# A change to a kernel

A Trainium2 kernel in raw Bass. Each change is traced through the code before it is run; then its result is given, and at the end why.

## The inputs

From the reference program:

~~~python
D_MODEL = 1024
BATCH = 1
SEQ = 512
DEPTH = 1
N_MIXERS = 2
N_META = 16
FOX_HEADS = 16
FOX_HEAD_DIM = D_MODEL // FOX_HEADS
FOX_Q_BLOCK = 128
HGRN_EXPAND = 128
HGRN_HEADS = D_MODEL // HGRN_EXPAND
HGRN_DK = HGRN_EXPAND
HGRN_DV = D_MODEL // HGRN_HEADS
HGRN_CHUNK = 64
FFN_HIDDEN = -(-8 * D_MODEL // (3 * 256)) * 256
N_FOX = (DEPTH + N_MIXERS - 1) // N_MIXERS
N_HGRN = DEPTH // N_MIXERS
EPS = 1e-6
CHUNK = 64
D_CONV = D_MODEL
CONV_K = 31
SSM_EXPAND = 2
D_INNER = SSM_EXPAND * D_MODEL
SSM_HEADDIM = 64
SSM_HEADS = D_INNER // SSM_HEADDIM
SSM_GROUPS = 4
SSM_HPG = SSM_HEADS // SSM_GROUPS
SSM_STATE = 128
SSM_CONV_K = 4
N_BRANCHES = 2
IN_GLU = 2 * D_CONV
IN_Z = D_INNER
IN_XBC = D_INNER + 2 * SSM_GROUPS * SSM_STATE
IN_DT = SSM_HEADS
IN_GATE = N_BRANCHES * D_MODEL
D_IN_PROJ = IN_GLU + IN_Z + IN_XBC + IN_DT + IN_GATE
MOE_GROUPS = 8
MOE_EXPERTS_PER_GROUP = 8
N_EXPERTS = MOE_GROUPS * MOE_EXPERTS_PER_GROUP
MOE_TOP_K = 2
D_FF_EXPERT = D_MODEL // 2
def setup_inputs(seed=0):
    out = dict(first_inputs(seed))
    for name, value in second_inputs(seed + 1).items():
        if name != "x":
            out[name + "_2"] = value
    return out
def setup_inputs(seed=0):
    import zlib
    import numpy as np
    out = dict(_drawn_inputs(seed))
    spreads = {}
    factors = {'attn_norm': 6.557,
     'ffn_norm': 3.544,
     'fox_q_norm': 8.0,
     'fox_k_norm': 8.0,
     'b_ada_2': 2.958,
     'norm1_g_2': 7.913,
     'cv_dw_b_2': 8.0,
     'cv_ln_g_2': 8.0,
     'cv_ln_b_2': 8.0,
     'ssm_conv_b_2': 8.0,
     'd_skip_2': 168.803,
     'ssm_norm_g_2': 8.0,
     'norm2_g_2': 6.317,
     'b_grp_2': 8.0,
     'b_er_2': 8.0,
     'final_g_2': 23.86}
    for name, (base, spread) in spreads.items():
        noise = np.random.default_rng([zlib.crc32(name.encode()), seed]).standard_normal(out[name].shape)
        drawn = base * np.exp(spread * noise) if base else spread * noise
        out[name] = jnp.asarray(drawn.astype(out[name].dtype))
    for name, factor in factors.items():
        out[name] = (out[name] * factor).astype(out[name].dtype)
    return out
~~~

## The kernel

This version passes the check below. Parts that the changes do not touch are left out, as marked.

~~~python
from collections import namedtuple
from contextlib import ExitStack
import numpy as np
import concourse.bass as bass
from concourse import mybir
F32 = mybir.dt.float32
U32 = mybir.dt.uint32
I32 = mybir.dt.int32
F32R = mybir.dt.float32r
ALU = mybir.AluOpType
ACT = mybir.ActivationFunctionType
AX = mybir.AxisListType.X
# ... lines 13 to 18 left out
NE = 64
# ... lines 20 to 22 left out
WC = 4096
CONST_COLS = [("ident", 128), ("ones", 128), ("bones", 128), ("ustrict", 128), ("cmask", 128), ("smask", 128),
              ("iota8", 8), ("iota64", 64), ("tok", 4), ("eps", 1), ("sel4", 1), ("sel16", 16), ("half", 1), ("val", 8), ("one_eps", 2), ("eps2", 1)]
PARAM_COLS = [("attn_norm", 8), ("ffn_norm", 8), ("final_norm", 8), ("qg", 1), ("kg", 1), ("bf", 1), ("norm1", 8),
              ("cvw", 248), ("cvb", 8), ("lng", 8), ("lnb", 8), ("scw", 96), ("scb", 24), ("dtb", 1), ("alog", 1),
              ("dsk", 16), ("sng", 16), ("norm2", 8), ("norm2r", 8), ("mod2r", 16), ("c", 8), ("bada", 48), ("rb", 72), ("wf", 128), ("wdt", 256)]
PARTS_AT = [(4224, 4096), (25984, 4096), (8448, 4224), (17792, 4096), (8320, 4096), (12416, 6144), (18560, 6144), (0, 4096), (4096, 4096), (8192, 4096), (12528, 4096), (12288, 4096), (28672, 4096), (16384, 4096), (24576, 4096)]
def offsets(cols):
    out, at = {}, 0
    for name, n in cols:
        out[name] = (at, n)
        at += n
    return out, at
CO, CN = offsets(CONST_COLS)
PO, PN = offsets(PARAM_COLS)
NG = 6
HALVES = [(0, 12), (12, 10)]
SEGL = [(0, 512), (512, 16)]
SEGT = [(0, 512)]
DMA_SEMS = ["const", "in0", "in1", "in2", "in3", "param", "ol", "c_d", "nck0", "nck1", "w0", "w1", "w2", "w3", "m0", "m1", "m2", "m3", "m4",
            "spill", "sgs0", "sgs1", "yspill", "ysp0", "ysp1", "y01", "ymix", "sgb", "x2b", "rw", "n2d0", "n2d1", "scat",
            "xg0", "xg1", "yo0", "yo1", "g2", "g2b", "acs_d", "ab0", "ab1", "ab2", "out"]
SEMS = ["sq", "sq_used", "dg", "lo_p", "lo_d", "hn", "hnm", "hn_hi", "sc", "gr_hi", "gr_lo", "gr_used",
# ... lines 46 to 52 stand in the diff
Split = namedtuple("Split", "hi lo ready")
Gran = namedtuple("Gran", "load cols nk raw_at")
Load = namedtuple("Load", "parts slot value")
class Banks:
    def __init__(self, ps, full, free):
        self.ps, self.full, self.free = ps, full, free
        self.turn, self.count, self.uses = 0, [0] * 8, {}
    def take(self, *key, bank=None, skip=()):
        if bank is None:
            while self.turn % 8 in skip:
                self.turn += 1
            bank = self.turn % 8
            self.turn += 1
        assert key not in self.uses, key
        self.uses[key] = Use(bank, self.count[bank], self.full[bank], self.free[bank], self.ps[:, bank, :])
        self.count[bank] += 1
    def __call__(self, *key):
        return self.uses[key]
class Once:
    def __init__(self, engine):
        self.engine, self.seen = engine, {}
    def wait_ge(self, sem, value):
        if self.seen.get(id(sem), 0) < value:
            self.seen[id(sem)] = value
            self.engine.wait_ge(sem, value)
class Count:
    def __init__(self, sem):
        self.sem, self.n = sem, 0
    def next(self):
        self.n += 1
        return self.sem
# ... lines 84 to 106 left out
    before, after = (sum(n for at, n in GATE_STEPS.items() if at < end) // 8 for end in (m, m + 1))
    return AHEAD + after - 1 if after > before else None
def conv_tiles(q):
    out = [(what, nt) for nt in (2 * q, 2 * q + 1) for what in ("ua", "ub")]
    return out + [(what, nt) for what in ("xbc", "cg") for nt in (2 * q, 2 * q + 1)]
def state_tiles():
    out = []
    for g in range(4):
        z = [("z", 4 * g + i) for i in range(4)]
        x = [("xbc", 12 + 4 * g + j) for j in range(4)] if g < 3 else [("eg", nt) for nt in range(NG, 8)]
        out += z[0:3] + x[0:2] + z[3:4] + x[2:4]
    return out
def bank_table(ps):
# ... lines 120 to 142 left out
        for tt in range(4):
# ... lines 144 to 155 left out
    ps.before = list(ps.count)
# ... lines 157 to 164 left out
    ps.turn = 0
# ... lines 166 to 190 left out
    for q in range(4):
        for what, nt in conv_tiles(q):
            t(what, nt, skip=taps)
# ... lines 194 to 199 left out
    for tt in range(4):
        t("bt", tt, skip=held)
    t("eg", 0, skip=held)
    t("eg", 1, skip=held)
    t("acc", skip=held)
    for nt in range(2, NG):
        t("eg", nt, skip=held)
# ... lines 207 to 219 left out
    for g in range(4):
# ... lines 221 to 236 left out
        t(*(("xbc", n) if g < 3 else ("eg", NG)))
# ... lines 238 to 243 left out
        t(*(("xbc", n + 1) if g < 3 else ("eg", NG + 1)))
# ... lines 245 to 263 left out
    for tt in range(4):
# ... lines 265 to 277 left out
    t("list")
    t("ov")
    def gather(q):
        t("mx", q, 0)
        t("mx", q, 1)
    gather(0)
    for n in range(NE + 2):
        if n < NE:
            if n % 2 == 0 and n + 2 < NE:
                gather(n // 2 + 1)
            if n < NE - 1:
                t("mh", n)
        if 1 <= n <= NE:
            t("mt", n - 1)
        if n == NE - 2:
            t("mh", NE - 1)
        if n >= 2:
            t("my", n - 2)
def weight_table(a, RG, RR, wf, wdt, sem):
    loads, grans, filled = [], [], [0, 0]
    def load(*parts):
        slot = len(loads) % 2
        ap = RG[:, slot * WC:(slot + 1) * WC]
        out = []
        for off, (nk, n), src in parts:
            out.append((ap[:, off:off + nk * n].rearrange("p (k n) -> p k n", k=nk), src))
        filled[slot] += 16 * (len(out) if loads else 2)
        loads.append(Load(out, sem[f"w{slot}"], filled[slot]))
# ... lines 306 to 362 left out
    for q in range(4):
        for half in range(2):
            tiles(*[at[what] + 128 * nt for what, nt in conv_tiles(q)[4 * half:4 * half + 4]])
# ... lines 366 to 377 left out
    by_tile.update(zip([("eg", nt) for nt in range(NG, 8)], held(tiles, *[8224 + 128 * nt for nt in range(NG, 8)])))
# ... lines 379 to 391 left out
def granule_uses(ps, gr_used):
# ... lines 393 to 406 left out
    for what in ("q", "g", "op"):
        for nt in range(8):
            whole(what, nt)
# ... lines 410 to 421 left out
    for nt in range(NG):
        whole("eg", nt)
# ... lines 424 to 437 left out
def build_program(nc, a):
    with ExitStack() as ctx:
        sem = {n: ctx.enter_context(nc.semaphore(n)) for n in DMA_SEMS + SEMS}
        osem = {n: ctx.enter_context(nc.semaphore("o_" + n)) for n in LOOP_SEMS}
        full = [ctx.enter_context(nc.semaphore(f"full{b}")) for b in range(8)]
# ... lines 443 to 449 left out
        A = ctx.enter_context(nc.sbuf_tensor("arena", [128, 32768], F32))
        RG = ctx.enter_context(nc.sbuf_tensor("ring", [128, 4 * WC], F32))
        CS = ctx.enter_context(nc.sbuf_tensor("consts_sb", [128, CN], F32))
        PR = ctx.enter_context(nc.sbuf_tensor("params_sb", [128, PN], F32))
        SCR = ctx.enter_context(nc.sbuf_tensor("scr", [128, 1640], F32))
        CBM = ctx.enter_context(nc.sbuf_tensor("cbm", [128, 512], F32))
        ST = ctx.enter_context(nc.sbuf_tensor("stat", [128, 16], F32))
        PS = ctx.enter_context(nc.psum_tensor("ps", [128, 8, 512], F32))
        RR = parts["ring_r"]
        PSF = PS[:, :, :].rearrange("p a b -> p (a b)")
        ps = Banks(PS, full, free)
# ... lines 461 to 477 left out
        def cols(x, a_):
            return x.rearrange("p (a b) -> p a b", a=a_)
# ... lines 480 to 541 left out
        gmax, gidx, emax, eidx, eg, el8 = (view(9088 + o, 4, 8) for o in (0, 32, 64, 96, 128, 200))
        s1, s2, gp, tmp1, tmp2 = (view(9248 + 4 * i, 4, 1) for i in (0, 1, 2, 5, 6))
# ... lines 544 to 547 left out
        KEEP = CBM[:, 0:64]
        WK = [cols(KEEP[:, 4 * i:4 * i + 4], 4) for i in range(2)]
# ... lines 550 to 570 left out
        G2, FG = SCR[:, 0:512], A[:, 11264:12288]
        SS = KEEP[:, 16:20]
        Y = [[A[:, 12288 + 2048 * tt + 1024 * i:12288 + 2048 * tt + 1024 * (i + 1)] for i in range(2)] for tt in range(4)]
        OUT = [A[:, 20480 + 1024 * tt:20480 + 1024 * (tt + 1)] for tt in range(4)]
# ... lines 575 to 626 left out
            return [(sem["adv"], n + 1)]
        def pv_done(m):
            if m % 4 == 3:
                u = ps("o", m // 4)
                return u.full, u.n + 1
            return sem["pv"], m + 1 - (m + 1) // 4
        ring9 = [(RG[:, i * WC:(i + 1) * WC], sem[f"w{i}"]) for i in range(4)] + [(A[:, 12288 + WC * i:12288 + WC * (i + 1)], sem[f"m{i}"]) for i in range(5)]
        if len(loads) % 2:
            ring9[0], ring9[1] = ring9[1], ring9[0]
        ring9 = [ring9[i] for i in (0, 1, 4, 8, 6, 3, 2, 5, 7)]
        before9 = [[ld.value for ld in loads if ld.slot is s] for _, s in ring9]
        before9 = [max(x) if x else 0 for x in before9]
        use_order = []
        for n in range(NE + 2):
            if n < NE - 1:
                use_order += [("w1", n), ("w3", n)]
            if n == NE - 2:
                use_order += [("w1", NE - 1), ("w3", NE - 1)]
            if n >= 2:
                use_order.append(("w2", n - 2))
        turn_of = {key: i for i, key in enumerate(use_order)}
        def matrix(*key):
# ... lines 649 to 654 stand in the diff
        XH = [Split(hidH, hidL, lambda k, k0=k0: (sem["hid_lo"], k0 + k + 1)) for k0, _ in HALVES]
        X1 = Split(n1H, n1L, lambda k: lows["n1", k])
        XC = Split(cvH, cvL, lambda k: lows["ln", k])
        XM = Split(mH, mL, lambda k: (sem["m_lo"], k + 1))
        def x_ready(p):
            if p < 4:
                u = ps("xbc", 8 + p)
                return u.free, u.n + 1
            return sem["xs"], p - 3
        def y_ready(k):
            return lows["y", k - 8 if k >= 8 else 8 + k]
        XY = [Split(yH[i], yL[i], lambda k, i=i: y_ready(8 * i + k)) for i in range(2)]
        def pe(e):
            w = Once(e)
            t_next = [0]
            def granule():
                t = t_next[0]
                t_next[0] += 1
                w.wait_ge(sem["gr_lo"], t + 1)
                return t, GH[t], GL[t]
            def tile(out, X, use, k0=0, first=True, last=True, between={}):
                t, wh, wl = granule()
# ... lines 677 to 748 left out
            def meta(u, ld, raw):
                w.wait_ge(loads[ld].slot, loads[ld].value)
# ... lines 751 to 789 left out
            w.wait_ge(sem["param"], 16)
# ... lines 791 to 963 left out
            whole("eg", 0, X=X1)
            whole("eg", 1, X=X1)
# ... lines 966 to 973 left out
            for nt in range(2, NG):
                whole("eg", nt, X=X1)
# ... lines 976 to 1022 left out
            for g in range(4):
# ... lines 1024 to 1047 left out
                whole(*(("xbc", n) if g < 3 else ("eg", NG)), X=X1)
# ... lines 1049 to 1053 left out
                whole(*(("xbc", n + 1) if g < 3 else ("eg", NG + 1)), X=X1)
# ... lines 1055 to 1091 left out
            def logits(k):
                w.wait_ge(sem["rwg"], 1)
# ... lines 1094 to 1131 left out
            w.wait_ge(sem["ohs"], 1)
# ... lines 1133 to 1136 left out
            fill(4, "list")
            u = ps("list")
            w.wait_ge(u.free, u.n)
            w.wait_ge(sem["asn"], 2)
            for i in range(2):
                w.wait_ge(sem["seat"], i + 1)
                for tt in range(4):
                    for hh in range(2):
                        m = e.matmul(u.ap[64 * hh:64 * hh + 64, 0:NE], SEAT[:, i, tt, :], ASN[i][:, tt, :], start=i == 0 and tt == 0, stop=i == 1 and tt == 3)
            m.then_inc(u.full, 1)
            u = ps("ov")
            w.wait_ge(sem["kp"], 1)
            w.wait_ge(u.free, u.n)
            e.matmul(u.ap[0:1, 0:OVER], KEEP[:, 24:25], ident[:, 0:OVER], start=True, stop=True).then_inc(u.full, 1)
            def rows(q):
                i = q % 2
                w.wait_ge(sem[f"xg{i}"], 16 * (q // 2 + 1))
                for half in range(2):
                    u = ps("mx", q, half)
# ... lines 1156 to 1160 left out
            def hidden(ex):
                q, s = divmod(ex, 2)
                w1, s1_, n1_ = matrix("w1", ex)
                w3, s3_, n3_ = matrix("w3", ex)
                u = ps("mh", ex)
                w.wait_ge(u.free, u.n)
                w.wait_ge(s1_, n1_)
                for k in range(8):
                    w.wait_ge(ps("mx", q, k // 4).free, ps("mx", q, k // 4).n + 1)
                    x = XT[q % 2][:, k, 64 * s:64 * s + 64]
                    e.matmul(u.ap[0:64], x, cols(w1, 8)[:, k, :], start=k == 0, stop=k == 7)
                    w.wait_ge(s3_, n3_)
                    m = e.matmul(u.ap[64:128], x, cols(w3, 8)[:, k, :], start=k == 0, stop=k == 7)
                m.then_inc(u.full, 1)
            def turn(ex):
                u, uh = ps("mt", ex), ps("mh", ex)
                w.wait_ge(uh.free, uh.n + 1)
                w.wait_ge(u.free, u.n)
                for j in range(4):
                    m = e.transpose(u.ap[:, j * 128:(j + 1) * 128], H13[ex % 2][:, j * 128:(j + 1) * 128], ident)
                m.then_inc(u.full, 1)
            def result(ex):
                w2, s2_, n2_ = matrix("w2", ex)
                u, ut = ps("my", ex), ps("mt", ex)
                w.wait_ge(s2_, n2_)
# ... lines 1186 to 1191 stand in the diff
            rows(0)
            for n in range(NE + 2):
                if n < NE:
                    if n % 2 == 0 and n + 2 < NE:
                        rows(n // 2 + 1)
                    if n < NE - 1:
                        hidden(n)
                if 1 <= n <= NE:
                    turn(n - 1)
                if n == NE - 2:
                    hidden(NE - 1)
                if n >= 2:
                    result(n - 2)
            def block(at, done):
                loop_wait(e, osem["gather"], done * 16)
                for k in range(8):
                    m = e.transpose(PS[:, 0, k * BLK:(k + 1) * BLK], OXG[:, k * 128:(k + 1) * 128], C("ident", 0, BLK)[:, 0:BLK])
                m.then_inc(osem["xt"], 1)
                loop_wait(e, osem["xtc"], done)
                loop_wait(e, osem["load"], done * 96)
                for k in range(8):
                    e.matmul(PS[0:64, 1, :], OXT[:, k, :], cols(EW[0], 8)[:, k, :], start=k == 0, stop=k == 7)
# ... lines 1214 to 1225 left out
        def over_count(e):
            e.wait_ge(ps("ov").free, ps("ov").n + 1)
            e.wait_ge(sem["ovi"], 1)
# ... lines 1229 to 1239 left out
        def act(e):
            w = Once(e)
            t_next = [0]
            def split_to(last):
                while t_next[0] <= min(last, len(grans) - 1):
# ... lines 1245 to 1247 left out
                    if ld is None:
                        w.wait_ge(sem["param"], 16)
                    else:
                        w.wait_ge(loads[ld].slot, 16 if t < 2 else loads[ld].value)
# ... lines 1252 to 1266 left out
            def root(u, name, nk, early=True):
# ... lines 1268 to 1271 left out
                return evict(ST[:, 0:4], u, ACT.Sqrt, src=u.ap[:, 0:4], scale=1.0 / nk, bias=C("eps"))
            def head_norm(stage, j):
                done, new = norm_at(stage, j)
                if done is not None:
                    w.wait_ge(sem["nrm"], done)
                    for seg, (s0, n) in enumerate(SEGL if done < 8 else SEGT):
                        u = ps("nm", done, seg)
                        evict(RST[:, s0:s0 + n], u, ACT.Sqrt, src=u.ap[:, :n], scale=1.0 / 64, bias=C("eps"))
# ... lines 1280 to 1296 left out
            e.dma_start(PR[:, :], a["params"]).then_inc(sem["param"], 16)
# ... lines 1298 to 1305 left out
            evict(ST[0:NM, 4:5], u, ACT.Sqrt, src=u.ap[0:NM, 0:1], scale=1.0 / D, bias=C("eps", 0, NM))
# ... lines 1307 to 1310 left out
            w.wait_ge(sem["param"], 16)
# ... lines 1312 to 1327 left out
            evict(FL[:, 0, NM:L], u, ACT.Identity, src=u.ap[0:16], bias=P("bf", 0, 16))
            u = ps("f", 1)
            evict(FL[:, 0, 0:NM], u, ACT.Identity, src=u.ap[0:16, :NM], bias=P("bf", 0, 16))
# ... lines 1331 to 1345 left out
            def gate(nt):
                if nt >= 4:
                    w.wait_ge(sem["o_lo"], nt - 3)
                evict(gate_rows(nt), ps("g", nt), ACT.Tanh, scale=0.5)
# ... lines 1350 to 1401 left out
            def squares_fin(k):
# ... lines 1403 to 1405 left out
                e.activation(x2[:, k, :], hT[:, k, NM:L], ACT.Identity, scale=pc("final_norm", k)).then_inc(sem["x2"], 1)
# ... lines 1407 to 1426 left out
            e.activation(ST[:, 4:8], ST[:, 4:8], ACT.Sqrt, scale=1.0 / D, bias=C("eps2")).then_inc(ps("fin7").free, 1)
# ... lines 1428 to 1432 left out
            for k in range(8):
                w.wait_ge(sem["n1"], k + 1)
                e.activation(n1H[:, k, :], TMP[k % 2][:, :T], ACT.Identity, bias=modcol(0, k)).then_inc(sem["n1_hi"], 1)
            u = ps("finq")
            evict(ST[:, 8:12], u, ACT.Sqrt, src=u.ap[:, 0:4], scale=1.0 / D, bias=C("eps"))
# ... lines 1438 to 1444 left out
            for q in range(4):
# ... lines 1446 to 1462 left out
                if q == 0:
                    next_tile()
                    u = ps("dt")
                    evict(dtT, u, ACT.Identity, src=u.ap[0:32], bias=P("dtb", 0, 32))
# ... lines 1467 to 1469 left out
            def early_gate(nt):
# ... lines 1471 to 1473 left out
                u = ps("eg", nt)
# ... lines 1475 to 1479 left out
            evict(MEAN, ps("red"), ACT.Copy, scale=1.0 / D)
# ... lines 1481 to 1488 left out
            for k in range(9):
                if k == 4:
                    next_tile()
                if k < 8:
                    w.wait_ge(sem["cvn"], k + 1)
                    e.activation(cv[:, k, :], cv[:, k, :], ACT.Silu, scale=pc("lng", k), bias=pc("lnb", k)).then_inc(sem["cv_s"], 1)
# ... lines 1495 to 1522 left out
            def pair_a(g, i):
# ... lines 1524 to 1526 left out
                for hh in range(2):
                    for c in range(4):
                        sl, at = slice(c * 128, (c + 1) * 128), c * 32 + 2 * p + hh
                        e.activation(m[:, hh, sl], m[:, hh, sl], ACT.Relu, bias=TK[:, 1, at:at + 1], scale=-1.0).then_inc(sem["mrel"], 1)
                w.wait_ge(sem["mrel"], 8 * p + 8)
                e.activation(m, m, ACT.Exp, scale=-1.0).then_inc(sem["mexp"], 1)
# ... lines 1533 to 1540 left out
            def last_gate(nt):
                u = ps("st", 3, 2)
                w.wait_ge(u.full, u.n + 1)
                evict(SG[:, nt, :], ps("eg", nt), ACT.Sigmoid)
# ... lines 1545 to 1596 left out
            def high_y(i):
                w.wait_ge(sem["yl"], 8 + i + 1)
                e.activation(yH[1][:, i, :], yT[:, i, :], ACT.Copy).then_inc(sem["y_hi"], 1)
# ... lines 1600 to 1617 left out
            for k in range(8):
                e.activation(yH[0][:, k, :], y01[:, k, :], ACT.Copy).then_inc(sem["y_hi"], 1)
            for c in range(2):
                for _ in range(8 if c else 5):
                    next_tile()
                for j in range(4):
                    nt = 4 * c + j
                    w.wait_ge(sem["mx"], nt + 1)
                    e.activation(mH[:, nt, :], ymix2[:, nt, :], ACT.Copy).then_inc(sem["m_hi"], 1)
# ... lines 1627 to 1645 left out
            w.wait_ge(sem["nr"], 1)
            for tt in range(4):
                e.activation(n2t[tt].rearrange("t (k p) -> t p k", k=8), h2t[:, tt, :].rearrange("t (p k) -> t p k", k=8), ACT.Identity,
                             scale=ST[:, tt:tt + 1]).then_inc(sem["nrow"], 1)
                w.wait_ge(sem["nrow"], tt + 1)
                e.dma_start(a["n2_d"][tt * 128:(tt + 1) * 128, :], n2t[tt]).then_inc(sem[f"n2d{tt % 2}"], 16)
            w.wait_ge(sem["rt_d"], 1)
            e.activation(eg, eg, ACT.Exp).then_inc(sem["rt_a"], 1)
            w.wait_ge(sem["rt_d"], 2)
            e.activation(eg, eg, ACT.Exp).then_inc(sem["rt_a"], 1)
            def gate_half(ex):
                u = ps("mt", ex)
                if ex >= 2:
                    um = ps("my", ex - 2)
                    w.wait_ge(um.full, um.n + 1)
                w.wait_ge(u.full, u.n + 1)
                e.activation(SL[ex % 2], cols(u.ap, 4)[:, :, 0:64], ACT.Silu).then_inc(sem["sl"], 1)
            for n in range(NE + 1):
                if n == 2:
                    for i in range(2):
                        w.wait_ge(sem[f"n2d{i}"], 32)
                        at = 2 * D + 512 * i
                        e.dma_start(G2[64 * i:64 * i + 64, :], a["g2_d"][:, at:at + 512].broadcast_to([64, 512])).then_inc(sem["g2b"], 16)
                    e.dma_start(FG, a["final_g"].broadcast_to([128, D])).then_inc(sem["param"], 16)
                if n < NE:
                    if n >= 2:
                        ut = ps("mt", n - 2)
                        w.wait_ge(ut.full, ut.n + 1)
                    u = ps("mh", n)
                    evict(H13[n % 2].rearrange("t (k p) -> t p k", k=4), u, ACT.Copy, src=u.ap.rearrange("t (p k) -> t p k", k=4))
                if n >= 1:
                    gate_half(n - 1)
            def block(at, done):
                loop_wait(e, osem["h"], done)
                e.activation(H13[0].rearrange("t (k p) -> t p k", k=4), PS[:, 1, :].rearrange("t (p k) -> t p k", k=4), ACT.Copy).then_inc(osem["hc"], 1)
                loop_wait(e, osem["ht"], done)
                e.activation(SL[0], cols(PS[:, 2, :], 4)[:, :, 0:64], ACT.Silu).then_inc(osem["silu"], 1)
            over_blocks(e, over_count(e), block)
            e.activation(SS, C("tok"), ACT.Sqrt).then_inc(sem["fc_a"], 1)
            w.wait_ge(sem["fc_a"], 1)
# ... lines 1686 to 1697 stand in the diff
        def dve(e):
            w = Once(e)
            d = Count(sem["dve_c"])
            def last():
                w.wait_ge(d.sem, d.n)
            def root_inverse(uses, n):
                for u in uses:
                    w.wait_ge(u.free, u.n + 1)
                e.reciprocal(RST[:, :n], RST[:, :n]).then_inc(d.next(), 1)
                last()
            def diagonal(r):
                return e.tensor_tensor(cols(RST[:, :T], 4), cols(ident, 1).broadcast_to([128, 4, 128]),
                                       r.rearrange("p (a b) -> p a b", b=1).broadcast_to([128, 4, 128]), ALU.mult).then_inc(sem["dg"], 1)
            def factors(u, ub, r):
                w.wait_ge(u.free, u.n + 1)
                e.reciprocal(r, r).then_inc(d.next(), 1)
                last()
                diagonal(r[:, 0:4])
                w.wait_ge(ub.full, ub.n + 1)
                return ub.ap
            def add_squares(name, k, n=T):
                rows0, adds0, nk = sums[name]
# ... lines 1720 to 1739 left out
            def head_norm(stage, j):
# ... lines 1741 to 1746 left out
                w.wait_ge(sem["param"], 16)
# ... lines 1748 to 1750 left out
            def ada(n):
                i, aw = ada_load[n]
                w.wait_ge(sem["sc"], 1)
                w.wait_ge(loads[i].slot, loads[i].value)
# ... lines 1755 to 1772 left out
            def log1p_ratio(u, s, q, turn):
# ... lines 1774 to 1776 left out
                e.reciprocal(s, s).then_inc(d.next(), 1)
# ... lines 1778 to 1798 left out
            e.reciprocal(ST[:, 0:4], ST[:, 0:4]).then_inc(d.next(), 1)
            w.wait_ge(ps("xq").free, ps("xq").n + 1)
            e.reciprocal(ST[0:NM, 4:5], ST[0:NM, 4:5]).then_inc(d.next(), 1)
# ... lines 1802 to 1804 left out
            w.wait_ge(sem["param"], 16)
# ... lines 1806 to 1865 left out
            for m in range(32 + 3):
# ... lines 1867 to 1881 left out
                if 1 <= m < 33:
                    w.wait_ge(sem["pexp"], 2 * m)
                    e.reciprocal(SUM[:, 2 * m - 2:2 * m], SUM[:, 2 * m - 2:2 * m]).then_inc(sem["prec"], 1)
# ... lines 1885 to 1920 left out
            e.reciprocal(ST[:, 0:4], ST[:, 0:4]).then_inc(d.next(), 1)
# ... lines 1922 to 1988 left out
            e.reciprocal(ST[:, 8:12], ST[:, 8:12]).then_inc(d.next(), 1)
# ... lines 1990 to 2134 left out
            def low_y(i):
                src, hi, lo = (yT, yH[1], yL[1]) if i < 8 else (y01, yH[0], yL[0])
                low("y", i, lo[:, i % 8, :], src[:, i % 8, :], hi[:, i % 8, :], sem["y_hi"], i + 1)
# ... lines 2138 to 2205 left out
            for nt in range(8):
# ... lines 2207 to 2209 left out
                else:
                    w.wait_ge(ps("eg", nt).free, ps("eg", nt).n + 1)
# ... lines 2212 to 2215 left out
                e.tensor_tensor(ymix2[:, nt, :], ymix2[:, nt, :], SG[:, nt, :], ALU.add).then_inc(sem["mx"], 1)
                w.wait_ge(sem["x2b"], 16)
                w.wait_ge(ps("rx").full, ps("rx").n + 1)
                e.tensor_tensor(x2b[:, nt, :], x2b[:, nt, :], ps("rx").ap, ALU.mult).then_inc(sem["x2r"], 1)
            w.wait_ge(sem["x2r"], 8)
# ... lines 2221 to 2230 left out
            e.tensor_tensor(RWG, RW, SC.rearrange("p (a b) -> p a b", b=1).broadcast_to([128, 8, 72]), ALU.mult).then_inc(sem["rwg"], 1)
# ... lines 2232 to 2245 left out
            e.reciprocal(ST[:, 0:4], ST[:, 0:4]).then_inc(sem["nr"], 1)
            e.memset(PRE[:, 0, :], 0.0).then_inc(d.next(), 1)
            w.wait_ge(sem["nr"], 1)
# ... lines 2249 to 2263 left out
            e.tensor_tensor(eg, LG[:, :, 0:8], bc(gmax[:, :, 0:1], 8), ALU.subtract).then_inc(sem["rt_d"], 1)
# ... lines 2265 to 2292 left out
            for k in range(1, 4):
                last()
                m = e.tensor_tensor(PRE[:, k + 1, :], PRE[:, k, :], OHS[:, k, :], ALU.add)
                m.then_inc(d.next() if k < 3 else sem["ohs"], 1)
            for i in range(2):
                val = C("val")[:, 4 * i:4 * i + 4].rearrange("p (a b) -> p a b", b=1)
                e.tensor_tensor(ASN[i], OH[i], bc(val, 64), ALU.mult).then_inc(sem["asn"], 1)
# ... lines 2300 to 2303 left out
            for i, seat in enumerate((tmp1, tmp2)):
                two_back()
                e.tensor_reduce(seat, OHS if i else msel, AX, ALU.add).then_inc(d.next(), 1)
            places = C("iota64").rearrange("p (o b a) -> p o a b", o=1, b=4).broadcast_to([128, 4, 16, 4])
            for i, seat in enumerate((tmp1, tmp2)):
                two_back() if i == 0 else last()
                e.tensor_tensor(SEAT[:, i].rearrange("p t (a b) -> p t a b", b=4), places,
                                seat.rearrange("p t (a b) -> p t a b", b=1).broadcast_to([128, 4, 16, 4]), ALU.is_equal).then_inc(sem["seat"], 1)
            e.tensor_copy(CNT, u.ap[:, 256:320]).then_inc(u.free, 1)
            u = ps("list")
            w.wait_ge(u.full, u.n + 1)
            e.tensor_scalar(EMPTY, u.ap[:, 0:NE], 0.0, NONE, ALU.is_equal, ALU.mult).then_inc(d.next(), 1)
            e.tensor_scalar(TOKF, u.ap[:, 0:NE], float(T), -float(T), ALU.is_gt, ALU.mult).then_inc(d.next(), 1)
            last()
            e.scalar_tensor_tensor(TOKF, u.ap[:, 0:NE], -1.0, TOKF, ALU.add, ALU.add).then_inc(d.next(), 1)
# ... lines 2319 to 2323 left out
            for s in range(2):
                e.tensor_copy(TOKROW[64 * s:64 * s + 64, :], TOKF[64 * s:64 * s + 64].rearrange("p (q s) -> p s q", s=2)[:, s, :]).then_inc(sem["list"], 1)
            e.scalar_tensor_tensor(YF, u.ap[:, 0:NE], C("half"), EMPTY, ALU.add, ALU.add).then_inc(u.free, 1)
            w.wait_ge(u.free, u.n + 1)
            e.tensor_copy(YROW, YF).then_inc(sem["list"], 1)
# ... lines 2329 to 2341 left out
            e.tensor_reduce(KEEP[:, 24:25], NB, AX, ALU.add).then_inc(sem["kp"], 1)
            vb = cols(VV, 1).broadcast_to([128, 4, 64])
            for i, seat in enumerate((tmp1, tmp2)):
# ... lines 2345 to 2348 left out
                e.tensor_tensor(s1, s1, seat, ALU.add).then_inc(d.next(), 1)
                e.tensor_scalar(s2, seat, float(BLK), NONE, ALU.is_lt, ALU.mult).then_inc(d.next(), 1)
                last()
                e.tensor_tensor(s1, s1, s2, ALU.add).then_inc(d.next(), 1)
                last()
                e.tensor_copy(SLOTU[:, 4 * i:4 * i + 4].rearrange("p (a b) -> p a b", b=1), s1).then_inc(sem["slot"], 1)
                w.wait_ge(sem["slot"], i + 1)
            e.tensor_scalar(VALU[:, 0, 0:4], C("tok"), 0.0, None, ALU.add).then_inc(sem["slot"], 1)
            e.tensor_scalar(VALU[:, 0, 4:8], C("tok"), 0.0, None, ALU.add).then_inc(sem["slot"], 1)
            e.tensor_scalar(VALU[:, 1, :], C("val"), -1.0, None, ALU.add).then_inc(sem["slot"], 1)
            e.tensor_scalar(VALU[:, 2, :], C("val"), 1023.0, None, ALU.add).then_inc(sem["slot"], 1)
            u = ps("ov")
            w.wait_ge(u.full, u.n + 1)
            e.tensor_copy(OVI[:, 0:OVER], u.ap[0:1, 0:OVER]).then_inc(u.free, 1)
            e.tensor_copy(OVI[:, OVER:OVER + 1], INC[0:1, 63:64]).then_inc(sem["ovi"], 1)
            w.wait_ge(sem["rt_a"], 1)
            e.tensor_reduce(s1, eg, AX, ALU.add).then_inc(d.next(), 1)
            last()
            e.reciprocal(gp, s1).then_inc(d.next(), 1)
            e.tensor_tensor(eg, emax, bc(emax[:, :, 0:1], 8), ALU.subtract).then_inc(sem["rt_d"], 1)
            w.wait_ge(sem["rt_a"], 2)
            e.tensor_reduce(s1, eg, AX, ALU.add).then_inc(d.next(), 1)
            last()
            e.reciprocal(s1, s1).then_inc(d.next(), 1)
            last()
            e.tensor_tensor(eg, eg, bc(s1, 8), ALU.mult).then_inc(d.next(), 1)
            last()
            e.tensor_tensor(s2, eg[:, :, 0:1], eg[:, :, 1:2], ALU.add).then_inc(d.next(), 1)
            last()
            e.reciprocal(s2, s2).then_inc(d.next(), 1)
            last()
# ... lines 2380 to 2386 stand in the diff
                i = q % 2
                if q >= 2:
                    u = ps("mh", 2 * q - 3)
                    w.wait_ge(u.full, u.n + 1)
                for half in range(2):
                    u = ps("mx", q, half)
                    w.wait_ge(u.full, u.n + 1)
                    for j in range(4):
                        k = 4 * half + j
                        m = e.tensor_scalar(XT[i][:, k, :], u.ap[:, 128 * j:128 * j + 128], SC2[:, k:k + 1], SH2[:, k:k + 1], ALU.mult, ALU.add)
                    m.then_inc(u.free, 1)
            rows(0)
            for n in range(NE + 2):
                if n < NE and n % 2 == 0 and n + 2 < NE:
                    rows(n // 2 + 1)
                if 1 <= n <= NE:
                    ex = n - 1
                    u = ps("mt", ex)
                    w.wait_ge(sem["sl"], ex + 1)
                    e.tensor_tensor(HT[ex % 2], SL[ex % 2], cols(u.ap, 4)[:, :, 64:128], ALU.mult).then_inc(u.free, 1)
                if n >= 2:
                    ex = n - 2
                    u = ps("my", ex)
                    if ex >= 2:
                        w.wait_ge(sem[f"yo{ex % 2}"], 16 * (ex // 2))
                    w.wait_ge(sem["g2b"], 32)
                    w.wait_ge(u.full, u.n + 1)
                    e.tensor_tensor(YO[ex % 2], u.ap, G2, ALU.mult).then_inc(u.free, 1)
            def block(at, done):
                loop_wait(e, osem["xt"], done)
                e.tensor_tensor(OXT, cols(PS[:, 0, :], 8), by_row(SC2, BLK), ALU.mult).then_inc(osem["xtm"], 1)
                loop_wait(e, osem["xtm"], done)
                e.tensor_tensor(OXT, OXT, by_row(SH2, BLK), ALU.add).then_inc(osem["xtc"], 1)
                loop_wait(e, osem["silu"], done)
                e.tensor_tensor(HT[0], SL[0], cols(PS[:, 2, :], 4)[:, :, 64:128], ALU.mult).then_inc(osem["mul"], 1)
                loop_wait(e, osem["y"], done)
                e.tensor_tensor(YO[0], PS[:, 3, :], G2, ALU.mult).then_inc(osem["yc"], 1)
            over_blocks(e, over_count(e), block)
            def total(tt):
                y0, y1 = Y[tt]
                w.wait_ge(sem[f"in{tt}"], 16 + 16 + 32)
                e.scalar_tensor_tensor(y0, y0, KEEP[:, tt:tt + 1], h2t[:, tt, :], ALU.mult, ALU.add).then_inc(d.next(), 1)
                last()
# ... lines 2430 to 2445 stand in the diff
            def split_to(last):
                while t_next[0] <= min(last, len(grans) - 1):
                    t = t_next[0]
                    t_next[0] += 1
                    w.wait_ge(sem["gr_hi"], t + 1)
                    e.tensor_tensor(GL[t], grans[t][1], GH[t].bitcast(F32), ALU.subtract).then_inc(sem["gr_lo"], 1)
            def tiles(n):
                for _ in range(n):
                    used[0] += 1
                    split_to(used[0] + 2)
            used = [0]
            def low(dst, src, hi, hi_sem, value, done):
                w.wait_ge(hi_sem, value)
                e.tensor_tensor(dst, src, hi.bitcast(F32), ALU.subtract).then_inc(done, 1)
            def normed_low(name, nk, dst, src, hi, hi_sem):
                for k in range(nk):
                    if k not in on_dve[name]:
                        low(dst(k), src(k), hi(k), hi_sem, k + 1, lows[name, k][0])
            w.wait_ge(sem["const"], 16)
            for name in ("tok_d", "row0_d", "row1_d"):
                e.dma_start(a[name].rearrange("(p n) o -> p (n o)", p=128), ones[:, 0:OVER * BLK // 128].bitcast(U32)).then_inc(sem["ol"], 16)
            split_to(1)
# ... lines 2468 to 2520 left out
            def low_y(*rows):
                for i in rows:
                    j, k = divmod(i, 8)
                    low(yL[1 - j][:, k, :], (yT, y01)[j][:, k, :], yH[1 - j][:, k, :], sem["y_hi"], i + 1, lows["y", i][0])
# ... lines 2525 to 2529 left out
            for c in range(2):
                tiles(8 if c else 5)
                for j in range(4):
                    nt = 4 * c + j
                    low(mL[:, nt, :], ymix2[:, nt, :], mH[:, nt, :], sem["m_hi"], nt + 1, sem["m_lo"])
# ... lines 2535 to 2538 left out
            def rows(q):
                i = q % 2
                if q >= 2:
                    u = ps("mx", q - 2, 1)
# ... lines 2543 to 2545 left out
            def results(ex):
                u = ps("my", ex)
                w.wait_ge(u.free, u.n + 1)
                w.wait_ge(sem["list"], 3)
                e.indirect_dma_start(a["y_d"], bass.IndirectOffsetOnAxis(ap=YROW[:, ex:ex + 1], axis=0), YO[ex % 2], None,
                                     bounds_check=4 * T - 1, oob_is_err=False).then_inc(sem[f"yo{ex % 2}"], 16)
            w.wait_ge(sem["list"], 2)
            w.wait_ge(sem["n2d0"], 32)
            w.wait_ge(sem["n2d1"], 32)
            for tt in range(4):
                for half in range(2):
                    u = ps("tok", tt, half)
                    w.wait_ge(u.full, u.n + 1)
            rows(0)
            rows(1)
            for n in range(NE + 2):
                if n % 2 == 0 and n + 4 < NE:
                    rows(n // 2 + 2)
                if n == 3:
                    w.wait_ge(sem["ol"], 48)
                    w.wait_ge(sem["slot"], 6)
                if n >= 2:
                    results(n - 2)
                if 3 <= n < 27:
                    i, at = divmod(n - 3, 8)
                    e.indirect_dma_start(a[("tok_d", "row0_d", "row1_d")[i]], bass.IndirectOffsetOnAxis(ap=SLOTU[:, at:at + 1], axis=0), VALU[:, i, at:at + 1], None,
                                         bounds_check=OVER * BLK - 1, oob_is_err=False).then_inc(sem["scat"], 16)
            def block(at, done):
                loop_wait(e, osem["load"], done * 96)
                e.indirect_dma_start(OXG, None, a["n2_d"], bass.IndirectOffsetOnAxis(ap=LX, axis=0), bounds_check=T - 1, oob_is_err=False).then_inc(osem["gather"], 16)
                loop_wait(e, osem["yc"], done)
                e.indirect_dma_start(a["y_d"], bass.IndirectOffsetOnAxis(ap=LY, axis=0), YO[0], None, bounds_check=4 * T - 1, oob_is_err=False).then_inc(osem["store"], 16)
# ... lines 2578 to 2583 stand in the diff
            def spread(p):
                if p >= 3:
                    u = ps("yd", p - 3)
                    w.wait_ge(u.full, u.n + 1)
                    w.wait_ge(sem["yg"], p - 2)
                else:
                    u = ps("co", 7)
                    w.wait_ge(u.full, u.n + 1)
                    w.wait_ge(sem["acs_d"], 16)
                    for k in range(2):
                        w.wait_ge(sem[f"sgs{k}"], 16 * (NG // 2))
                done = sem[f"ab{p % 3}"]
                rows = a["acs_d"].rearrange("(o h) n -> o h n", o=1)
                e.dma_start(MB[p % 3], rows[:, 2 * p:2 * p + 2].broadcast_to([128, 2, T])).then_inc(done, 16)
                for hh in range(2):
                    e.dma_start(EB[p % 3][64 * hh:64 * hh + 64, :], a["acs_d"][2 * p + hh:2 * p + hh + 1].broadcast_to([64, T])).then_inc(done, 16)
            (dst, src), = loads[0].parts
            e.dma_start(dst[:, :, 0:256], src[:, :, 0:256]).then_inc(loads[0].slot, 16)
            for i in range(3):
                w.wait_ge(sem[f"in{i}"], 16)
            w.wait_ge(loads[0].slot, 16)
            e.dma_start(dst[:, :, 256:512], src[:, :, 256:512]).then_inc(loads[0].slot, 16)
# ... lines 2606 to 2609 left out
            for i, ld in enumerate(loads):
# ... lines 2611 to 2617 left out
                if any(i == at for at, _ in ada_load.values()):
                    w.wait_ge(loads[i - 1].slot, loads[i - 1].value)
                for dst, src in ld.parts if i else ():
                    e.dma_start(dst, src).then_inc(ld.slot, 16)
# ... lines 2622 to 2628 left out
                    u = ps("o", 7)
                    w.wait_ge(u.full, u.n + 1)
                    for j in range(4):
                        if j >= 2:
                            w.wait_ge(sem["o_lo"], 5 + j)
                        e.dma_start(hT[:, 2 * j:2 * j + 2, :], a["xT"][:, 2 * j:2 * j + 2, :]).then_inc(sem[f"in{j}"], 16)
                for p in pairs_after.get(i, ()):
                    spread(p)
            for i, (what, ex) in enumerate(use_order):
                ap, s, _ = matrix(what, ex)
                if i < 2:
                    for rs, value in released(len(loads) - 2 + i):
                        w.wait_ge(rs, value)
                elif i < 9:
                    u = ps("so" if i < 5 else "mo", 7)
                    w.wait_ge(u.full, u.n + 1)
                    if i == 4:
                        w.wait_ge(sem["m_hi"], 8)
                    if i == 7:
                        w.wait_ge(sem["xg0"], 16)
                else:
                    kind, old = use_order[i - 9]
# ... lines 2651 to 2657 stand in the diff
                for i, (name, k) in enumerate((("w1", 8), ("w3", 8), ("w2", 4))):
                    src = a[name].rearrange("x (p k) n -> x p k n", p=128)[bass.ds(ex, 1)].rearrange("x p k n -> (x p) k n")
                    e.dma_start(cols(EW[i], k), src).then_inc(osem["load"], 16)
                for name, dst in (("tok_d", LX), ("row0_d", LY[0:BLK]), ("row1_d", LY[BLK:2 * BLK])):
                    e.dma_start(dst, a[name].rearrange("(x j) o -> x j o", j=BLK)[bass.ds(at, 1)].rearrange("x j o -> (x j) o")).then_inc(osem["load"], 16)
            n = over_count(e)
            w.wait_ge(sem["scat"], 16 * 24)
            for ex in (NE - 2, NE - 1):
                u = ps("my", ex)
                w.wait_ge(u.free, u.n + 1)
                w.wait_ge(sem[f"yo{ex % 2}"], 16 * NE // 2)
            e.sem_inc(osem["next"], 1)
            over_blocks(e, n, block)
            e.wait_ge(osem["next"], n + 1)
            e.sem_inc(osem["end"], 1)
# ... lines 2673 to 2679 stand in the diff
        block.sync(sp)
        block.tensor(pe)
        block.scalar(act)
        block.vector(dve)
        block.gpsimd(pool)
def shape_constants():
    i = np.arange(128)
    c = np.zeros((128, CN), np.float32)
    def put(name, x):
        at, n = CO[name]
        c[:, at:at + n] = x
    put("ident", np.eye(128))
    put("ones", 1.0)
    put("bones", (i[:, None] // 64 == i[None] // 64))
    put("ustrict", i[:, None] < i[None])
    put("cmask", np.where(i[None] <= i[:, None], 0.0, -1e30))
    put("smask", i[None] >= i[:, None])
    put("iota8", np.arange(8)[None])
    put("iota64", np.arange(64)[None])
    put("tok", i[:, None] + 128 * np.arange(4)[None])
    put("eps", EPS)
    put("sel4", (i[:, None] % 32 == 0))
# ... lines 2702 to 2738 left out
def arrays(x):
    xt = np.concatenate([x["meta_tokens"], x["x"][0]], axis=0)
    return {
# ... lines 2742 to 2747 left out
        "w_mix_out": x["w_mix_out_2"][0], "w1": x["w1_2"][0], "w3": x["w3_2"][0], "w2": x["w2_2"][0],
        "final_g": x["final_g_2"].reshape(1, D),
    }
def declare(nc, arr):
    a = {k: nc.dram_tensor("in_" + k, v.shape, mybir.dt.from_np(v.dtype), kind="ExternalInput").ap() for k, v in arr.items()}
    a["out"] = nc.dram_tensor("out_0", (T, D), F32, kind="ExternalOutput").ap()
# ... lines 2754 to 2766 left out
~~~

## The check

Each version is built for the chip and then run in the instruction-level simulator with its race detector on. The run must end, and the outputs must be finite and agree with the reference within bounds. A version can fail by a data race, a semaphore race, a deadlock, NaN or inf, wrong values, a read of memory that it has not written, or a refusal by the build. The simulator fills memory that was never written with NaN and refuses most reads of bytes that still belong to an earlier tile. The race detector takes semaphore waits and drains, with what follows from them, as order. Queue order serves between TensorE's matmuls and transposes, except in the row-tile case below; on another engine it does not order a compute instruction's write after an earlier compute instruction's read, whatever the distance. It also counts as data races, when nothing orders them, two engines on one PSUM bank and 32-partition quadrant, reads included; two matmuls from different row tiles of one tiling mode into one bank and quadrant; and two Pool instructions in which different Q7 cores both read or both write the same 16 partitions, the cores being counted from each operand's start partition. A wait on an engine's compute instruction covers its earlier compute instructions. Most reads of SBUF or PSUM bytes last written under another tensor's name are refused, padding included.

## Change 1, to the kernel above

~~~diff
--- before.py
+++ after.py
@@ -46,7 +46,7 @@
         "nsq", "nrm", "lp_d", "lp_a", "cscan", "nckm", "qk", "sdone", "pmax", "pexp", "prec", "pnorm", "pv", "o_hi", "o_lo",
         "adv", "gs", "hx", "hid_hi", "hid_lo", "x2", "n1", "n1_hi", "uzero", "cv", "xbc", "bc", "alog", "acs",
         "tk_d", "tk2", "cvc", "cvn", "cv_s", "cv_hi", "xs", "cb", "mrel", "mexp", "mm", "xd", "yg", "yl",
-        "y_hi", "mx", "x2r", "m_hi", "m_lo", "rwg", "nr", "nrow", "rt_d", "rt_a", "wk", "ohs", "kp", "ovi", "slot", "list", "asn", "seat",
+        "y_hi", "mx", "x2r", "m_hi", "m_lo", "rwg", "nr", "nrow", "rt_d", "rt_a", "gained", "ohs", "kp", "ovi", "slot", "list", "asn", "seat",
         "xt", "sl", "ht", "fc_a", "fc_d", "res", "dve_c"]
 LOOP_SEMS = ["load", "gather", "xt", "xtm", "xtc", "h", "hc", "ht", "silu", "mul", "y", "yc", "store", "next", "end", "pad"]
 Use = namedtuple("Use", "bank n full free ap")
@@ -649,6 +649,9 @@
             i = turn_of[key]
             ap, s = ring9[i % 9]
             return ap, s, before9[i % 9] + 16 * (i // 9 + 1)
+        def last_half():
+            i = len(use_order) % 9
+            return ring9[i][1], before9[i] + 16 * (len(use_order) // 9 + 1)
         XN = Split(hnH, hnL, lambda k: lows["x", k])
         XO = Split(oH, oL, lambda k: (sem["o_lo"], k + 1))
         XF = Split(fH, fL, lambda k: lows["fn", k])
@@ -1186,6 +1189,8 @@
                 w.wait_ge(ut.free, ut.n + 1)
                 w.wait_ge(u.free, u.n)
                 for k in range(4):
+                    if ex == NE - 1 and k == 2:
+                        w.wait_ge(*last_half())
                     for hh in range(2):
                         m = e.matmul(u.ap[64 * hh:64 * hh + 64], HT[ex % 2][:, k, :], cols(w2, 4)[:, k, 512 * hh:512 * hh + 512], start=k == 0, stop=k == 3)
                 m.then_inc(u.full, 1)
@@ -1686,12 +1691,22 @@
             w.wait_ge(osem["end"], 1)
             for tt in range(4):
                 rows_of(e, tt, 1)
+            def scaled(tt):
+                w.wait_ge(sem["fc_d"], inverse_done(tt))
+                w.wait_ge(sem["gained"], tt + 1)
+                e.activation(OUT[tt], OUT[tt], ACT.Identity, scale=SS[:, tt:tt + 1]).then_inc(sem["res"], 1)
             for tt in range(4):
                 y0, y1 = Y[tt]
-                w.wait_ge(sem["fc_d"], tt + 1)
+                w.wait_ge(sem["fc_d"], total_done(tt))
                 e.activation(y1, y0, ACT.Square, accum_out=SS[:, tt:tt + 1]).then_inc(sem["fc_a"], 1)
                 w.wait_ge(sem["fc_a"], 2 * tt + 2)
                 e.activation(SS[:, tt:tt + 1], SS[:, tt:tt + 1], ACT.Sqrt, scale=1.0 / D, bias=C("eps")).then_inc(sem["fc_a"], 1)
+                if tt >= 1:
+                    scaled(tt - 1)
+        def total_done(tt):
+            return 2 * tt if tt else 1
+        def inverse_done(tt):
+            return 2 * tt + 3 if tt < 3 else 8
         def rows_of(e, tt, i):
             src = a["y_d"].rearrange("(c i t) n -> i t c n", c=2, i=2)[i, 128 * tt:128 * tt + 128]
             e.dma_start(cols(Y[tt][i], 2), src).then_inc(sem[f"in{tt}"], 16)
@@ -2380,7 +2395,7 @@
             e.tensor_tensor(s2, s2, gp, ALU.mult).then_inc(d.next(), 1)
             last()
             for i in range(2):
-                e.tensor_tensor(WK[i], eg[:, :, i:i + 1], s2, ALU.mult).then_inc(sem["wk"], 1)
+                e.tensor_tensor(WK[i], eg[:, :, i:i + 1], s2, ALU.mult).then_inc(d.next(), 1)
             def by_row(x, n):
                 return x.rearrange("p (a b) -> p a b", b=1).broadcast_to([128, x.shape[1], n])
             def rows(q):
@@ -2430,16 +2445,16 @@
                 e.scalar_tensor_tensor(y0, y1, KEEP[:, 4 + tt:5 + tt], y0, ALU.mult, ALU.add).then_inc(sem["fc_d"], 1)
             def normed(tt):
                 w.wait_ge(sem["fc_a"], 2 * tt + 3)
-                e.reciprocal(SS[:, tt:tt + 1], SS[:, tt:tt + 1]).then_inc(d.next(), 1)
-                last()
-                e.scalar_tensor_tensor(OUT[tt], Y[tt][0], SS[:, tt:tt + 1], FG, ALU.mult, ALU.mult).then_inc(sem["res"], 1)
-            w.wait_ge(sem["wk"], 2)
+                e.reciprocal(SS[:, tt:tt + 1], SS[:, tt:tt + 1]).then_inc(sem["fc_d"], 1)
+            last()
             w.wait_ge(sem["param"], 32)
             total(0)
             for tt in range(1, 4):
                 total(tt)
                 normed(tt - 1)
             normed(3)
+            w.wait_ge(sem["fc_d"], 8)
+            e.scalar_tensor_tensor(OUT[3], Y[3][0], SS[:, 3:4], FG, ALU.mult, ALU.mult).then_inc(sem["fc_d"], 1)
         def pool(e):
             w = Once(e)
             t_next = [0]
@@ -2578,6 +2593,10 @@
                 loop_wait(e, osem["store"], done * 16)
                 e.sem_inc(osem["next"], 1)
             over_blocks(e, over_count(e), block)
+            w.wait_ge(sem["param"], 32)
+            for tt in range(3):
+                w.wait_ge(sem["fc_d"], total_done(tt))
+                e.tensor_tensor(OUT[tt], Y[tt][0], FG, ALU.mult).then_inc(sem["gained"], 1)
         def sp(e):
             w = Once(e)
             pairs_after = dict(zip(ssd_load[1:] + [ssd_load[-1] + 1], ((0, 1, 2, 3), (4, 5), (6, 7), (8, 9), (10, 11), (12, 13), (14,), (15,))))
@@ -2651,7 +2670,14 @@
                     u = ps("my" if kind == "w2" else "mh", old)
                     w.wait_ge(u.full, u.n + 1)
                 src = a[what][ex].rearrange("(p k) n -> p k n", p=128)
-                e.dma_start(cols(ap, 4 if what == "w2" else 8), src).then_inc(s, 16)
+                if i < len(use_order) - 1:
+                    e.dma_start(cols(ap, 4 if what == "w2" else 8), src).then_inc(s, 16)
+                else:
+                    e.dma_start(cols(ap, 4)[:, 0:2], src[:, 0:2]).then_inc(s, 16)
+                    kind, old = use_order[i - 8]
+                    u = ps("my" if kind == "w2" else "mh", old)
+                    w.wait_ge(u.full, u.n + 1)
+                    e.dma_start(cols(ap, 4)[:, 2:4], src[:, 2:4]).then_inc(last_half()[0], 16)
             def block(at, done):
                 loop_wait(e, osem["next"], done)
                 ex = e.value_load(OVI[0:1, bass.ds(at, 1)], min_val=0, max_val=NE - 1)
@@ -2673,7 +2699,10 @@
             for tt in range(4):
                 rows_of(e, tt, 0)
             for tt in range(4):
-                w.wait_ge(sem["res"], tt + 1)
+                if tt < 3:
+                    w.wait_ge(sem["res"], tt + 1)
+                else:
+                    w.wait_ge(sem["fc_d"], 9)
                 e.dma_start(a["out"][tt * 128:(tt + 1) * 128, :], OUT[tt]).then_inc(sem["out"], 16)
             w.wait_ge(sem["out"], 64)
         block = ctx.enter_context(nc.Block())
~~~

### Trace

1. Hunks in order.
   - Semaphore `wk` becomes `gained`.
   - `last_half()` names a ring semaphore and value.
   - PE's last `result` gains a wait at `k == 2`.
   - ACT gains `scaled` (in place on `OUT[0..2]`, increments `res`), and its `fc_d` values come from `total_done` and `inverse_done`.
   - `WK` writes count on `dve_c`.
   - DVE `normed` shrinks to a reciprocal counting on `fc_d`, and `OUT[3]` is made at the end.
   - Pool gains three multiplies into `OUT[0..2]`.
   - SP splits the last weight DMA in two and waits on `fc_d` 9 for the last output.

2. Names. `total_done` and `inverse_done` stand at the indentation of `rows_of`, inside `build_program`. They are therefore visible to `act` and `pool`, which run only at `block.scalar(act)` and `block.gpsimd(pool)`. `last_half` sits beside `matrix` and closes over `ring9`, `before9` and `use_order`. `sem["wk"]` is gone: both printed users are replaced. Any use in a left-out line cannot be seen, and the diff shows no other.

3. Index of the last load. In `use_order`, n=0 gives 0 and 1, n=1 gives 2 and 3, and n=2..61 give three each from 4. So n=61 gives 181 (`w1` 61), 182 (`w3` 61) and 183 (`w2` 59). n=62 gives 184 to 188, and n=63, 64, 65 give 189, 190, 191. The length is 192 and the last entry is `("w2", 63)` at 191. Its slot is 191 % 9 = 2, with value `before9[2]` + 16·22. One 16 from the first half completes that value, since indices 2, 11, ..., 182 gave 21 earlier ones.

4. `last_half()`: 192 % 9 = 3 and 192 // 9 = 21, so it returns slot 3's semaphore at `before9[3]` + 16·22. Slot 3 holds indices 3, 12, ..., 183, which is 21 loads. The extra DMA supplies the 22nd, so the wait can be met and no later load competes. After the permutation slot 3 is `m4` and slot 2 is `m0`.

5. Could the extra increment on `m4` help meet the wait for load 183? The DMA page warns that two DMAs in flight on one semaphore mix their counts. SP issues the second half only after `use_order[i - 8]`, index 183 = `("w2", 59)`, through `ps("my", 59).full`. PE's `result(59)` does `w.wait_ge(s2_, n2_)` on that load before its matmuls, so load 183 has landed and its wait has passed before the new increment exists. The full wait closes this.

6. Could either half overwrite live bytes? Both go to `ap` of slot 2, last read as `w3` of expert 61. `use_order[i - 9]` is index 182, and the unchanged `mh` wait gives `ps("mh", 61).full`, put on the last matmul of `hidden(61)`. That precedes both DMAs. Shapes: `w2[ex]` is 512 rows viewed as `p k n` with k=4; `[:, 0:2]` matches on both sides, and `[:, 2:4]` likewise.

7. PE reads. For ex=63, k=0 and 1 follow the `m0` wait, and k=2 and 3 follow the `m4` wait before either `hh`. `Once` has seen 21·16 on `m4`, below 22·16, so the wait is really emitted. The accumulation group merely pauses. A cycle would need `my` 59 to depend on load 191; `result(59)` needs only index 183, so none exists.

8. `WK`. Both writes call `d.next()`. Before `total(0)`, `last()` waits for `d.n`, which counts them, since nothing between lowers it and `block` uses only `osem`. `total` then reads `KEEP[:, tt]` and `KEEP[:, 4 + tt]` as scalars with that wait behind them. The VectorE page says program order does not make such a scalar read safe in the very next op.

9. `fc_d` by hand on DVE: total(0) 1, total(1) 2, normed(0) 3, total(2) 4, normed(1) 5, total(3) 6, normed(2) 7, normed(3) 8, final multiply 9. `total_done` gives 1, 2, 4, 6, and `inverse_done` gives 3, 5, 7, 8. All agree. DVE alone increments it.

10. ACT. After the table warm-up `fc_a` is 1; each tt adds two, so the square is 2tt+2 and the root 2tt+3, which `normed` waits for. Order on ACT: fc_d 1, 2, then `scaled(0)` with fc_d 3, then 4, `scaled(1)` with 5, then 6, `scaled(2)` with 7. These rise, so `Once` drops none. Does `scaled(2)` block DVE? `normed(3)` needs fc_a 9, produced before `scaled(2)`. `normed(2)` needs fc_a 7 from tt=2. Pool needs only fc_d 1, 2, 4. No cycle.

11. Pool multiplies. Operands are SBUF fp32 [128, 1024], legal on GpSimd. Each starts at partition 0, so each core stays on its own 16 partitions. `Y[tt][0]` was last written by `total`'s second instruction, which carries the awaited `fc_d`. ACT's square concurrently reads `Y[tt][0]` and writes `Y[tt][1]`, while Pool touches neither for writing. `FG` comes from ACT's DMA, and `w.wait_ge(sem["param"], 32)` needs both param DMAs complete.

12. Old contents of `OUT`: `A[:, 20480:24576]` is ring slot `m2`, so PE was its reader. Does Pool's write follow? Pool waits on `fc_d`, DVE waited on `in{tt}`, and those SP row loads are issued after SP saw `my` 62 and 63 `free` and the end of the blocks. `my` 63 is freed by DVE after PE's `full`, which covers all earlier matmuls. The write is ordered. `h2t` is read by later totals while Pool writes `OUT`; `h2t`'s definition is left out, but it must survive the expert phase, when all of 12288 to 32768 receives weights, so it cannot lie under `OUT`.

13. `scaled(tt)` reads `OUT[tt]` after `gained` tt+1, which one engine increments in order, and reads `SS[:, tt]` after its reciprocal. Its scale is a per-partition SBUF operand, legal on ScalarE. DVE's reciprocal of another tt touches another column. `OUT[3]` is written only by DVE after `fc_d` 8, which covers `SS[:, 3]` and `Y[3][0]`; `FG` has the DVE's own param wait.

14. SP output: tt 0, 1, 2 wait for `res` 1, 2, 3, which ACT makes in that order; tt 3 waits for `fc_d` 9. Each DMA thus follows its final write. Arithmetic is y·g·(1/rms) in another order, a rounding difference only.

15. Weighing: no fault was met. The riskiest new access is the second half of the last weight load, counted on another slot's semaphore; `kind, old = use_order[i - 8]` with its full wait closes it. The next riskiest, Pool's `OUT` write, closes at `w.wait_ge(sem["fc_d"], total_done(tt))`. What remains is the left-out lines. The forecast is a pass.

Verdict before the run: it passes the check (chance of passing: 92 in 100).

### Result

The version passed the check. It also gave the right result on a Trainium2 chip.

## Why change 1 passed

A near version failed with a semaphore race:

~~~text
SemaphoreRace: SP (I-675) increments semaphore 118:m4 from 336 to 352 and is not ordered after PE (I-10332)'s wait for it >= 336, which can be met by SP (I-661) (incremented it to 336) and also by this update: on hardware the wait may pass after either.
~~~

From that version to this one:

~~~diff
--- before.py
+++ after.py
@@ -2675,4 +2675,7 @@
                 else:
                     e.dma_start(cols(ap, 4)[:, 0:2], src[:, 0:2]).then_inc(s, 16)
+                    kind, old = use_order[i - 8]
+                    u = ps("my" if kind == "w2" else "mh", old)
+                    w.wait_ge(u.full, u.n + 1)
                     e.dma_start(cols(ap, 4)[:, 2:4], src[:, 2:4]).then_inc(last_half()[0], 16)
             def block(at, done):
~~~

The easiest break is the second half of the last weight load. It goes into slot 2's buffer but counts on slot 3's semaphore, `m4`, through `last_half()`. That semaphore already served load 183, `("w2", 59)`, which takes it to 16·21 = 336; the extra increment makes 352.

What keeps it right is `kind, old = use_order[i - 8]` with `w.wait_ge(u.full, u.n + 1)`. Index 191 − 8 = 183, so SP waits for `ps("my", 59).full`. PE sets that only after `result(59)` has passed `w.wait_ge(s2_, n2_)`, the wait for 336.

The near version lacks these lines. It waits only for index 182, expert 61's `mh`, and PE issues `hidden(61)` before `result(59)`. SP's I-675 (336 to 352) is then unordered with PE's wait I-10332, likely the one in `result(59)`, which I-661 was meant to meet.

The deciding rule is behind the message: a wait that either of two updates can meet is a race, unless the update that it did not count is ordered after the wait or after the increments that it counted. The Trainium skill's page "DMA: Bandwidth & Descriptors" gives the hardware reason: engines' partial completions of two DMAs in flight on one semaphore can fill a count early. No chip run of the near version is shown, so harm there is possible but not established.

The other moved work closes too: the `fc_d` counts 1 to 9 match `total_done` and `inverse_done`.

The trace in hindsight. The forecast was right. Steps 3 to 5 decided it: 192 loads, the last at index 191 in slot 2, the borrowed slot 3, and the wait on index 183 before the extra increment. The near version's 336 and 352 confirm those counts, with `before9[3]` being 0.



Step 2 rested on no left-out line using `wk`. Step 12 inferred where `h2t` lies, since its definition is left out, and steps 8 and 12 rested on `over_blocks`, whose body is not printed. The pass settles these for the simulator's check; the chip run gave the right result.

To carry over. When a split DMA borrows another slot's semaphore, find the last wait on that semaphore's earlier value and check that the issuing engine waits for something that follows it or follows the increments that it counted. A wait that only frees the destination buffer need not cover this.
